# A change to a kernel

A Trainium2 kernel in raw Bass. Each change is traced through the code before it is run; then its result is given, and at the end why.

## The inputs

From the reference program:

~~~python
D_MODEL = 1024
BATCH = 1
SEQ = 256
DEPTH = 4
CHUNK = 64
N_MIXERS = 3
N_RET = (DEPTH + 2) // 3
N_CONV = (DEPTH + 1) // 3
N_SB = DEPTH // 3
RET_HEADS = 4
RET_DK = D_MODEL // RET_HEADS
RET_DV = 2 * D_MODEL // RET_HEADS
ROPE_BASE = 10000.0
CONV_WIDTH = 31
SB_HEADS = 16
SB_DH = D_MODEL // SB_HEADS
SB_BLOCK = 128
D_FF = 4 * D_MODEL
EPS = 1e-6
DEPTH_2 = 2
CONV_WIDTH_2 = D_MODEL
CONV_K = 3
POOL_WIDTH = D_MODEL
POOL_GROUPS = 4
POOL_WINDOWS = (2, 4, 8, 16)
N_HEADS = 16
N_KV_HEADS = 4
HEAD_DIM = D_MODEL // N_HEADS
WINDOW = 128
BLOCK = 128
N_BUCKETS = 32
MAX_DISTANCE = 128
N_BRANCHES = 3
D_FF_2 = -(-8 * D_MODEL // (3 * 256)) * 256
NEG_INF = -1e30
Q_WIDTH = N_HEADS * HEAD_DIM
KV_WIDTH = N_KV_HEADS * HEAD_DIM
IN_SIZES = (CONV_WIDTH_2, CONV_WIDTH_2, CONV_WIDTH_2, POOL_WIDTH, Q_WIDTH, KV_WIDTH, KV_WIDTH,
            D_MODEL, D_MODEL, D_MODEL)
IN_TOTAL = sum(IN_SIZES)
_drawn_inputs = setup_inputs
def setup_inputs(seed=0):
    out = dict(first_inputs(seed))
    for name, value in second_inputs(seed + 1).items():
        if name != "x":
            out[name + "_2"] = value
    return out
def setup_inputs(seed=0):
    import zlib
    import numpy as np
    out = dict(_drawn_inputs(seed))
    spreads = {}
    factors = {'ret_gn_b': 4.958,
     'conv_pw1_b': 7.506,
     'conv_dw_b': 3.756,
     'conv_ln_w': 3.452,
     'conv_ln_b': 7.954,
     'conv_pw2_b': 4.692,
     'sb_q_norm': 8.0,
     'sb_k_norm': 8.0,
     'pool_scale_2': 5.308,
     'attn_sink_2': 8.0,
     'g_ffn_2': 3.052,
     'g_final_2': 8.071,
     'rel_bias_2': 3.796}
    for name, (base, spread) in spreads.items():
        noise = np.random.default_rng([zlib.crc32(name.encode()), seed]).standard_normal(out[name].shape)
        drawn = base * np.exp(spread * noise) if base else spread * noise
        out[name] = __import__('jax').numpy.asarray(drawn.astype(out[name].dtype))
    for name, factor in factors.items():
        out[name] = (out[name] * factor).astype(out[name].dtype)
    return out
~~~

## The kernel

This version passes the check below. Parts that the changes do not touch are left out, as marked.

~~~python
import numpy as np
import concourse.bass as bass
from concourse import mybir
F32 = mybir.dt.float32
F32R = mybir.dt.float32r
ALU = mybir.AluOpType
WITH_SQRT, WITH_EXP_AND_LN = 3, 6
ACT = mybir.ActivationFunctionType
AX = mybir.AxisListType
P = 128
D = 1024
SEQ = 256
KT = D // P
UNIT = 4096
EPS = 1e-6
NEG = -1e30
RET_HEADS, RET_DK, RET_DV, CHUNK = 4, 256, 512, 64
SB_HEADS, SB_DH = 16, 64
TAPS = 31
# ... lines 20 to 35 left out
def constant_tables():
# ... lines 37 to 42 left out
    seen = s // CHUNK <= t // CHUNK
# ... lines 44 to 51 left out
    before = s < t
# ... lines 53 to 71 left out
def ffn_order(n):
    order = [("A", 0)]
# ... lines 74 to 83 left out
    def cols(w, first, second=None):
        second = first + 256 if second is None else second
        unit(rows_on_partitions(w[:, first:first + 256]), rows_on_partitions(w[:, second:second + 256]))
    def tokens(w, first, second=None):
# ... lines 88 to 175 left out
class Place:
# ... lines 177 to 188 left out
        self.seen = {}
# ... lines 190 to 192 left out
    def add(self, per, times):
# ... lines 194 to 204 left out
    def due(self, name, n=1):
        assert self.it is None
        self.seen[name] = self.seen.get(name, 0) + n
        return self.seen[name]
def repeat(engine, S, count, per, body):
    before = S.counts()
    with engine.Fori(0, count) as it:
        S.it, S.per = it, per
        body()
    S.it = None
# ... lines 215 to 228 left out
def build_program(nc, stream, columns, x_in, rows, tables, rel_bias, bias_rows, scratch, out):
# ... lines 230 to 235 left out
    with ctx:
        def sb(name, shape, dt=F32):
            return ctx.enter_context(nc.sbuf_tensor(name, shape, dt))
        def sem(name):
            return ctx.enter_context(nc.semaphore(name))
# ... lines 241 to 243 left out
        x = sb("x", [P, 2, D])
        act_hi = sb("act_hi", [P, KT, SEQ], F32R)
        act_lo = sb("act_lo", [P, KT, SEQ], F32R)
        hid_hi = sb("hid_hi", [P, KT, SEQ], F32R)
        hid_lo = sb("hid_lo", [P, KT, SEQ], F32R)
        val = sb("val", [P, 2, 1024])
        gate = sb("gate", [P, 2, 1024])
        cols = sb("cols", [P, n_cols])
        ident = sb("ident", [P, P])
        small = sb("small", [P, 128])
        work = sb("work", [P, 16384])
        xs = work[:, 8192:10240].rearrange("p (a d) -> p a d", a=2)
        ss, rinv, rstd = small[:, 0:16], small[:, 16:32], small[:, 32:48]
        top = small[:, 48:56].rearrange("p (b g) -> p b g", b=2)
        neg_top = small[:, 56:64].rearrange("p (b g) -> p b g", b=2)
        sum_exp = small[:, 64:72].rearrange("p (b g) -> p b g", b=2)
        sink_arg = small[:, 72:80].rearrange("p (b g) -> p b g", b=2)
        sink_exp = small[:, 80:88].rearrange("p (b g) -> p b g", b=2)
        stats = small[:, 88:100].rearrange("p (a n) -> p a n", a=2)
        mean_var = small[:, 100:104].rearrange("p (a n) -> p a n", a=2)
        acc = ctx.enter_context(nc.psum_tensor("acc", [P, 2, D], F32))
# ... lines 265 to 269 left out
        pair_full = sem("pair_full")
# ... lines 271 to 274 left out
        value_ready = sem("value_ready")
        act_hi_done = sem("act_hi_done")
        act_lo_done = sem("act_lo_done")
        acc_half = sem("acc_half")
        x_ready = sem("x_ready")
        ss_ready = sem("ss_ready")
        rinv_ready = sem("rinv_ready")
        rstd_ready = sem("rstd_ready")
        first_copied = sem("first_copied")
        diag_ready = sem("diag_ready")
        xs_ready = sem("xs_ready")
        qk_ready = sem("qk_ready")
        scores_ready = sem("scores_ready")
# ... lines 288 to 293 stand in the diff
        softplus_ready = sem("softplus_ready")
        logw_ready = sem("logw_ready")
        weights_ready = sem("weights_ready")
        max_ready = sem("max_ready")
        exp_ready = sem("exp_ready")
        z_full = sem("z_full")
        z_drained = sem("z_drained")
        turned_full = sem("turned_full")
        turned_drained = sem("turned_drained")
        out_full = sem("out_full")
        out_drained = sem("out_drained")
        opened = sem("opened")
        bias_product = sem("bias_product")
        bias_vec = sem("bias_vec")
        vec = sem("vec")
# ... lines 309 to 321 left out
        def place_of(u, piece):
            return slice(piece * UNIT // 2, piece * UNIT // 2 + widths[u] // 2)
# ... lines 324 to 327 left out
        def four(s):
            return slice(4 * s, 4 * s + 4)
        def tiles(ap, t=SEQ):
            return ap.rearrange("p (k t) -> p k t", t=t)
        R_Q, R_K = tiles(work[:, 0:2048]), tiles(work[:, 2048:4096])
        R_DECAY = work[:, 4096:5632].rearrange("p (h t) -> p h t", h=RET_HEADS)
        R_COS, R_SIN = (work[:, a:a + 256].rearrange("p (a d) -> p a d", a=2) for a in (5632, 5888))
        R_GAIN = work[:, 6144:6656].rearrange("p (g d) -> p g d", g=2)
        R_V = work[:, 10240:12288].rearrange("p (b a d) -> p b a d", b=2, a=2)
        R_SG = work[:, 8192:10240].rearrange("p (b a d) -> p b a d", b=2, a=2)
        R_S = work[:, 7680:8064]
        R_GN = work[:, 12288:13312].rearrange("p (g d) -> p g d", g=2)
        R_N = work[:, 13312:14336].rearrange("p (a d) -> p a d", a=2)
        R_T = work[:, 14336:15360].rearrange("p (a d) -> p a d", a=2)
# ... lines 342 to 348 stand in the diff
        C_B = work[:, 6784:7808]
        C_PE_TILES = (3, 5, 7)
        C_SPACE = [(work, 10240, 48), (work, 4352, 16), (work, 7808, 19),
                   (val[:].rearrange("p b n -> p (b n)"), 0, 10)]
        C_DIAG = [region[:, a + P * i:a + P * (i + 1)] for region, a, n in C_SPACE for i in range(n)]
        S_QA, S_QB, S_K = (tiles(work[:, a:a + 2048]) for a in (0, 2048, 4096))
        S_V = work[:, 6144:8192].rearrange("p (a d) -> p a d", a=2)
        S_MASK, S_BOUND = work[:, 14336:14720], work[:, 14720:15104]
        S_TRI, S_ONES = work[:, 15104:15232], work[:, 15232:15360]
        S_GAIN = work[:, 15360:15488].rearrange("p (g d) -> p g d", g=2)
        S_Z, S_L = (work[:, a:a + 3072].rearrange("p (b h t) -> p b h t", b=4, h=2) for a in (8192, 11264))
        H_MERGED = work[:, 0:2048].rearrange("p (i n) -> p i n", i=2)
        H_UP = work[:, 2048:4096].rearrange("p (a d) -> p a d", a=2)
        H_CV = tiles(work[:, 4096:6144])
        H_U = tiles(work[:, 6144:7176], SEQ + 2)
        H_Q = tiles(work[:, 7176:9224])
        H_K = tiles(work[:, 9224:9736])
        H_V = work[:, 9736:10248].rearrange("p (a d) -> p a d", a=2)
        H_S = [work[:, a:a + 1024].rearrange("p (g t) -> p g t", t=SEQ) for a in (10248, 11272)]
# ... lines 368 to 380 left out
        def _(sp):
            S = Place()
            def load():
# ... lines 384 to 386 left out
                for piece in range(2):
                    rows_n = P * n // D
                    row = S.at(S.row, "row")
                    src = stream[row:row + rows_n, :] if S.it is None else stream[bass.ds(row, rows_n), :]
                    if n > D:
                        src = src.rearrange("(p a) n -> p (a n)", p=P)
                    sp.dma_start(raw[slot][:, place_of(S.u, piece)], src).then_inc(arrived[slot][piece], 16)
# ... lines 394 to 408 left out
            sp.dma_start(ident[:], tables["identity"]).then_inc(loaded, 16)
# ... lines 410 to 423 left out
        def _(pool):
            S = Place()
            def fetch(dst, src, done=table):
                pool.dma_start(dst, src).then_inc(done, 16)
            def row_of(src):
                return src.partition_broadcast(P)
            def zero(ap, value=0.0):
                pool.memset(ap, value).then_inc(zeroed, 1)
                pool.wait_ge(zeroed, S.due("zeroed"))
            def region_free():
                pool.wait_ge(released, S.due("released"))
# ... lines 435 to 456 left out
            def diagonals(n):
                for m in range(TAPS):
                    nc.gpsimd.tensor_scalar(C_DIAG[TAPS * n + m], ident[:], colv("dw_w", KT * m + C_PE_TILES[n]), None,
                                            ALU.mult).then_inc(diag_ready, 1)
# ... lines 461 to 466 left out
            for part in range(4):
                hs = slice(4 * part, 4 * part + 4)
                pool.dma_start(scratch[hs], bias_rows[hs].unsqueeze(1).broadcast_to([4, P, 512])).then_inc(stored, 16)
# ... lines 470 to 514 left out
        def _(pe):
            S = Place()
            mm, tr = nc.tensor.matmul, nc.tensor.transpose
# ... lines 518 to 524 left out
            def open_pair():
                if S.p >= 2:
                    pe.wait_ge(drained[S.p % 2], S.at(S.p // 2, "p", 1, 2))
                S.p += 1
                return pair[(S.p - 1) % 2]
# ... lines 530 to 534 left out
            def await_drained(p):
                pe.wait_ge(drained[p % 2], p // 2 + 1)
# ... lines 537 to 573 left out
            def turn_half(a):
                o = halves[a]
                pe.wait_ge(xs_ready, S.due("xs_ready"))
                for k in range(KT):
                    last = tr(o[:, P * k:P * (k + 1)], xs[:, a, P * k:P * (k + 1)], ident[:])
                last.then_inc(pair_full, 1)
# ... lines 580 to 606 left out
            def turn_first():
                pe.wait_ge(first_copied, S.due("first_copied"))
                transpose_into(halves[0], xs[:, 0, :].rearrange("p (a d) -> p a d", a=2))
            def unit_r(a_hi, a_lo, at, k_n, first, final):
                def add(a, n, i, h, l):
# ... lines 612 to 640 left out
            def transpose_into(o, src):
# ... lines 642 to 644 left out
                last.then_inc(pair_full, 1)
            def mlp(chunks, k_n):
                def mul_b(first, final):
                    await_chunks(1)
                    unit_r(hid_hi, hid_lo, 4 * ((S.c - 1) % 2), k_n, first, final)
                def step(first):
                    unit_f(middle=turn_first if first else None)
                    mul_b(first, False)
                mlp_walk(pe, S, chunks, {"u": 4, "p": 2, "c": 2}, lambda: first_unit("F"), step, lambda: mul_b(False, True))
            def retention(with_bias):
                uses = []
                for i in range(4):
                    if i == 0:
                        first_unit("T")
                    else:
                        if i == 3 and with_bias:
                            pe.wait_ge(table, 16 * TABLES_BIAS)
                            pe.wait_ge(zeroed, 2)
                            mm(acc[:, 0, 0:512], B_REL, B_HOT, start=True, stop=True).then_inc(bias_product, 1)
                        unit_t()
                        pe.wait_ge(qk_ready, S.due("qk_ready"))
                        uses.append(transposes(R_ROT))
                for h in range(RET_HEADS + 1):
# ... lines 668 to 670 left out
                    if h == 0:
                        pe.wait_ge(qk_ready, S.due("qk_ready"))
                        uses.append(transposes(R_ROT))
                        for use in uses:
                            await_drained(use)
                    else:
                        pe.wait_ge(gated_ready, S.due("gated_ready"))
                        transposes(R_N)
                    if h < RET_HEADS:
                        o = open_pair()
                        for s in range(2):
                            to, frm = (slice(0, SEQ), slice(0, SEQ)) if s == 0 else (slice(SEQ, SEQ + P), slice(P, SEQ))
                            for f in (2 * h, 2 * h + 1):
                                last = mm(o[:, to], R_K[:, f, s * P:(s + 1) * P], R_Q[:, f, frm],
                                          start=f == 2 * h, stop=f == 2 * h + 1)
                        last.then_inc(pair_full, 1)
                        s_use = S.p - 1
                        unit_t()
                        await_drained(v_use)
                        await_drained(s_use)
                        o = open_pair()
                        mm(o[:, 0:512], R_S[:, 0:P], R_V[:, h % 2, 0, :], start=True, stop=True)
                        mm(o[:, 512:1024], R_S[:, P:2 * P], R_V[:, h % 2, 0, :], start=True, stop=False)
                        mm(o[:, 512:1024], R_S[:, 2 * P:3 * P], R_V[:, h % 2, 1, :], start=False, stop=True
                           ).then_inc(pair_full, 1)
                    if h > 0:
# ... lines 697 to 734 stand in the diff
                    unit_r(act_hi, act_lo, 4 * i, 4, i == 0, i == 1)
            def stick_breaking():
                def z(j):
                    o = open_ring()
                    for i, q in enumerate((S_QA, S_QB)):
                        mm(o[:, 512 * i:512 * i + SEQ], S_K[:, j, 0:P], q[:, j, :], start=True, stop=True)
                        last = mm(o[:, 512 * i + SEQ:512 * i + SEQ + P], S_K[:, j, P:SEQ], q[:, j, P:SEQ],
                                  start=True, stop=True)
                    last.then_inc(ring_full, 1)
                uses = []
                for i in range(6):
                    if i == 0:
                        first_unit("T")
                    else:
                        unit_t()
                    if 1 <= i <= 4:
                        pe.wait_ge(qk_ready, S.due("qk_ready"))
                        uses.append(transposes(val[:, (i - 1) % 2, :].rearrange("p (a d) -> p a d", a=2)))
                    if i >= 4:
                        uses.append(S.p - 1 if i == 5 else S.p - 2)
                    if i == 4:
                        pe.wait_ge(zeroed, ZEROED_SB)
                        await_drained(uses[0])
                        await_drained(uses[2])
# ... lines 759 to 761 left out
                for use in uses:
                    await_drained(use)
                def suffix_sums(j):
                    pe.wait_ge(scores_ready, S.due("scores_ready"))
                    o = open_pair()
                    for i in range(2):
                        m, b = S_L[:, j % 4, i, :], 512 * i
                        mm(o[:, b:b + SEQ], S_TRI, m[:, 0:SEQ], start=True, stop=False)
                        mm(o[:, b + P:b + SEQ], S_ONES, m[:, SEQ:SEQ + P], start=False, stop=True)
                        last = mm(o[:, b + SEQ:b + SEQ + P], S_TRI, m[:, SEQ:SEQ + P], start=True, stop=True)
                    last.then_inc(pair_full, 1)
                def outputs(j):
                    pe.wait_ge(weights_ready, S.due("weights_ready"))
                    o = open_pair()
                    for i in range(2):
                        w, b = S_Z[:, j % 4, i, :], 512 * i
                        mm(o[:, b:b + SEQ], S_V[:, 0, P * j:P * j + P], w[:, 0:SEQ], start=True, stop=False)
                        last = mm(o[:, b + P:b + SEQ], S_V[:, 1, P * j:P * j + P], w[:, SEQ:SEQ + P],
                                  start=False, stop=True)
                    last.then_inc(pair_full, 1)
# ... lines 782 to 792 left out
            def hybrid(layer):
# ... lines 794 to 808 left out
                def z(j):
                    if j == 0:
                        for use in qkv:
                            await_drained(use)
# ... lines 813 to 821 left out
                def turn(j, outs):
                    pe.wait_ge(scores_ready, S.due("scores_ready"))
# ... lines 824 to 867 left out
                for use in up:
                    await_drained(use)
                for i in range(2):
# ... lines 871 to 875 left out
                    last.then_inc(pair_full, 1)
# ... lines 877 to 914 left out
        def _(act):
            S = Place()
            run = nc.scalar.activation
            def split_piece(v, piece):
# ... lines 919 to 922 left out
                run(w_hi[slot][:, part], raw[slot][:, part], ACT.Copy).then_inc(hi_done, 1)
# ... lines 924 to 932 left out
            def use(by_unit=True):
                S.p += 1
                S.f += 0 if by_unit else 1
                slot = (S.p - 1) % 2
                return pair[slot], drained[slot], slot
            def await_pair():
                act.wait_ge(pair_full, S.f)
            def result(first=False):
# ... lines 941 to 943 left out
                run(xs[:, 0, :].rearrange("p (a d) -> p a d", a=2), acc[:, :, 0:512], ACT.Copy).then_inc(first_copied, 1)
                ahead(S.u + 1)
                o, done, slot = use(False)
                await_pair()
                return o, done, slot
            def await_drained(p):
                act.wait_ge(drained[p % 2], S.at(p // 2 + 1, "p", 1, 2))
            def load_table(functions):
                nc.scalar.add_instruction(mybir.InstLoadActFuncSet(
                    act_func_set_id=functions, name=nc.get_next_instruction_name(),
                    engine=mybir.EngineType.Activation, ins=[], outs=[]))
            def link(ins):
                ins.then_inc(sca, 1)
                act.wait_ge(sca, S.due("sca"))
            def round_chunk(dst, src=None):
                if src is None:
                    n = dst.shape[1] * dst.shape[2]
                    src = tiles(val[:, S.c % 2, 0:n])
                run(dst, src, ACT.Copy).then_inc(act_hi_done, 1)
# ... lines 963 to 966 left out
            def roots(n):
                act.wait_ge(rinv_ready, S.due("rinv_ready"))
                run(rstd[:, 0:n], rinv[:, 0:n], ACT.Sqrt).then_inc(rstd_ready, 1)
            def norm_half(a, first=False):
                if first:
                    act.wait_ge(x_in_place[a], 16)
                else:
                    act.wait_ge(x_ready, S.due("x_ready"))
                run(xs[:, a, :], x[:, a, :], ACT.Square, scale=D ** -0.5,
                    accum_out=ss[:, a:a + 1]).then_inc(ss_ready, 1)
                act.wait_ge(rinv_ready, S.due("rinv_ready"))
                run(rstd[:, a:a + 1], rinv[:, a:a + 1], ACT.Sqrt).then_inc(rstd_ready, 1)
            def norm(first=False, row=False, roots_loaded=True):
# ... lines 980 to 983 left out
                for a in range(2):
# ... lines 985 to 992 left out
                    for g in range(2):
                        if g == 1:
                            await_drained(S.p - 1)
# ... lines 996 to 1016 left out
            def mlp2():
                def make(ahead_too):
# ... lines 1019 to 1022 left out
                    await_drained(S.p - 1)
# ... lines 1024 to 1030 left out
            def retention():
                def rotate_evac(i):
                    o, done, _ = use(False)
                    await_pair()
                    dst = (R_Q, R_K)[i // 2][:, four(i % 2), :]
                    run(dst, tiles(o[:]), ACT.Copy, scale=1.0 if i < 2 else RET_DK ** -0.5).then_inc(done, 1)
                for i in range(4):
                    next_unit()
                    o, done, slot = use()
                    run(xs[:, i % 2, :], o[:], ACT.Copy).then_inc(done, 1)
                    await_drained(S.p - 1)
# ... lines 1042 to 1049 left out
                for h in range(RET_HEADS + 1):
                    if h < RET_HEADS:
                        next_unit()
                        o, done, _ = use()
                        run(R_V[:, h % 2, :, :], o[:].rearrange("p (a d) -> p a d", a=2), ACT.Copy).then_inc(done, 1)
                    if h == 0:
                        rotate_evac(3)
                    else:
                        o, done, _ = use(False)
                        if h < RET_HEADS:
                            await_drained(S.p - 1)
                            round_chunk(hid())
                        else:
                            await_pair()
                            round_chunk(hid(), tiles(o[:]))
                    if h < RET_HEADS:
                        use(False)
                        next_unit()
                        o, done, _ = use()
# ... lines 1069 to 1075 left out
            def conformer():
                def convolved(n):
                    o, done, _ = use(False)
                    await_pair()
                    k = C_PE_TILES[n]
                    run(C_Y[:, k, :], o[:, 0:SEQ], ACT.Identity, bias=colv("dw_b", k)).then_inc(done, 1)
                for i in range(4):
                    o, done, slot = result(i == 0)
                    if i == 0:
                        act.wait_ge(zeroed, ZEROED_CONV)
                    for t in range(2):
                        run(C_U[:, 2 * i + t, TAPS - 1:UW], o[:, SEQ * t:SEQ * (t + 1)], ACT.Identity,
                            bias=colv("pw1_b", 2 * i + t))
                    for t in range(2):
                        last = run(C_GATE[:, 2 * i + t, :], o[:, 512 + SEQ * t:512 + SEQ * (t + 1)],
                                   ACT.Sigmoid, bias=colv("pw1_b", KT + 2 * i + t))
                    last.then_inc(done, 1)
# ... lines 1093 to 1110 stand in the diff
                    round_chunk(act_hi[:, four(i), :])
                S.u += 2
            def stick_breaking():
                def turned_evac(i):
                    o, done, _ = use(False)
                    await_pair()
                    o = tiles(o[:])
                    if i < 2:
                        run(S_QA[0:64, four(i), :], o[0:64, :, :], ACT.Copy, scale=SB_DH ** -0.5)
                        run(S_QB[64:128, four(i), :], o[64:128, :, :], ACT.Copy, scale=SB_DH ** -0.5).then_inc(done, 1)
                    else:
                        run(S_K[:, four(i % 2), :], o, ACT.Copy).then_inc(done, 1)
                def exp_abs(j):
                    for i in range(2):
# ... lines 1125 to 1128 left out
                        run(S_Z[:, (j + i) % 4, :, :], o, ACT.Copy).then_inc(ring_drained[i], 1)
                    act.wait_ge(ring_drained[1], S.q // 2)
                    for i in range(2):
                        lg = S_L[:, (j + i) % 4, :, :]
                        last = run(lg, lg, ACT.Exp, scale=-1.0)
                    link(last)
                def softplus(j):
                    for i in range(2):
                        lg = S_L[:, (j + i) % 4, :, :]
                        run(lg, lg, ACT.Ln, bias=1.0).then_inc(softplus_ready, 1)
                for i in range(6):
                    if i == 5:
                        ahead(S.u + 1)
                        load_table(WITH_EXP_AND_LN)
# ... lines 1143 to 1146 left out
                    if i < 4:
                        run(xs[:, i % 2, :], o[:], ACT.Copy).then_inc(done, 1)
                        await_drained(S.p - 1)
                        run(gate[:, slot, :], xs[:, i % 2, :], ACT.Square, scale=SB_DH ** -0.5).then_inc(ss_ready, 1)
                    else:
                        run(S_V[:, :, 512 * (i - 4):512 * (i - 3)], o[:].rearrange("p (a d) -> p a d", a=2),
                            ACT.Copy).then_inc(done, 1)
# ... lines 1154 to 1157 left out
                def weights(j):
                    for i in range(2):
                        act.wait_ge(logw_ready, S.due("logw_ready"))
                        w = S_Z[:, (j + i) % 4, :, :]
                        run(w, w, ACT.Exp).then_inc(weights_ready, 1)
                def chunk(i, last_use):
                    await_drained(last_use)
# ... lines 1165 to 1179 left out
            def hybrid(layer):
                base = 8 * layer
                def c_part():
                    o, done, slot = use()
                    run(gate[:, slot, 0:512], o[:, 0:512], ACT.Copy).then_inc(gate_ready, 1)
                def exps(j):
                    b = j % 2
                    act.wait_ge(max_ready, S.due("max_ready"))
# ... lines 1188 to 1190 left out
                    run(sink_exp[:, b, :], sink_arg[:, b, :], ACT.Exp).then_inc(exp_ready, 1)
                def turned(j):
# ... lines 1193 to 1195 left out
                    run(H_PT[:, j % 2, :, :, :], acc[:, 1, :].rearrange("p (h a t) -> p h a t", h=2, a=2),
                        ACT.Copy).then_inc(turned_drained, 1)
# ... lines 1198 to 1200 left out
                for i in range(2):
                    o, done, slot = result(i == 0)
                    run(H_Q[:, four(i), :], tiles(o[:]), ACT.Copy).then_inc(done, 1)
# ... lines 1204 to 1206 left out
                run(H_V, o[:, 512:1024].rearrange("p (a d) -> p a d", a=2), ACT.Copy).then_inc(done, 1)
                for slot in range(14):
                    if slot % 2 == 0 and slot:
# ... lines 1210 to 1212 left out
                        if f < 2:
                            o, done, _ = use()
                            run(H_MERGED[:, f, :], o[:], ACT.Copy).then_inc(done, 1)
                        elif f < 4:
                            o, done, _ = use()
                            run(H_UP[:, :, 512 * (f - 2):512 * (f - 1)], o[:].rearrange("p (a d) -> p a d", a=2),
                                ACT.Copy).then_inc(done, 1)
# ... lines 1220 to 1243 left out
                for i in range(2):
                    use(False)
                    await_drained(S.p - 1)
                    round_chunk(hid_hi[:, four(i), :])
                def sigmoid(dst):
                    next_unit()
                    o, done, slot = use()
                    run(dst, o[:], ACT.Sigmoid).then_inc(done, 1)
# ... lines 1252 to 1259 left out
                for i in range(2):
                    next_unit()
                    use()
                    await_drained(S.p - 1)
# ... lines 1264 to 1292 left out
        def _(dve):
            S = Place()
            tt, ts, stt, copy = (nc.vector.tensor_tensor, nc.vector.tensor_scalar,
                                 nc.vector.scalar_tensor_tensor, nc.vector.tensor_copy)
            def split_piece(v, piece):
                slot, part = v % 2, place_of(v, piece)
                dve.wait_ge(hi_done, S.at(2 * v + 1 + piece, "u", 2))
                tt(w_lo[slot][:, part], raw[slot][:, part], w_hi[slot][:, part].bitcast(F32),
                   ALU.subtract).then_inc(lo_done, 1)
# ... lines 1302 to 1310 left out
            def use(by_unit=True):
                S.p += 1
                S.f += 0 if by_unit else 1
                slot = (S.p - 1) % 2
                return pair[slot], drained[slot], slot
            def result(first=False):
                next_unit()
                if first:
                    ahead(S.u + 1)
                    o, done, slot = use(False)
                    dve.wait_ge(pair_full, S.f)
                    return o, done, slot
                return use()
            def fetch_pair():
                o, done, slot = use(False)
                dve.wait_ge(pair_full, S.f)
                return o, done
            def await_drained(p):
                dve.wait_ge(drained[p % 2], S.at(p // 2 + 1, "p", 1, 2))
            def link(ins):
                ins.then_inc(vec, 1)
                dve.wait_ge(vec, S.due("vec"))
            def rest_chunk(hi, lo, src=None):
                if src is None:
                    n = hi.shape[1] * hi.shape[2]
                    src = tiles(val[:, S.c % 2, 0:n])
                S.c += 1
                dve.wait_ge(act_hi_done, S.at(S.c, "c"))
                tt(lo, src, hi.bitcast(F32), ALU.subtract).then_inc(act_lo_done, 1)
# ... lines 1340 to 1343 left out
            def inverse(dst, src, scale=1.0):
                link(ts(dst, src, scale, EPS, ALU.mult, ALU.add))
                nc.vector.reciprocal(dst, dst).then_inc(rinv_ready, 1)
            def await_roots():
                dve.wait_ge(rstd_ready, S.due("rstd_ready"))
            def release():
                nc.vector.memset(small[:, 120:121], 0.0).then_inc(released, 1)
# ... lines 1351 to 1354 left out
            def residual_half(a):
                if a == 0:
                    dve.wait_ge(acc_half, S.due("acc_half"))
                else:
                    dve.wait_ge(piece_used, 2 * S.u)
                tt(x[:, a, :], acc[:, a, :], x[:, a, :], ALU.add).then_inc(x_ready, 1)
            def inverse_rms(a):
                dve.wait_ge(ss_ready, S.due("ss_ready"))
                inverse(rinv[:, a:a + 1], ss[:, a:a + 1])
            def row_norm_half(a, dst):
                inverse_rms(a)
                if a == 0:
                    dve.wait_ge(row_in, 16 * S.due("row_norms"))
                await_roots()
                stt(dst[:, a, :], x[:, a, :], rstd[:, a:a + 1], ROW, ALU.mult, ALU.mult).then_inc(x_ready, 1)
            def norm(name, add=True, row=False):
# ... lines 1371 to 1375 left out
                for a in range(2):
# ... lines 1377 to 1388 left out
                    await_roots()
                    ts(xs[:, a, :], x[:, a, :], rstd[:, a:a + 1], None, ALU.mult).then_inc(xs_ready, 1)
# ... lines 1391 to 1394 left out
                    for g in range(2):
                        tt(tiles(val[:, g, 512 * a:512 * (a + 1)], P), tiles(o[:, 512 * g:512 * (g + 1)], P),
                           by_tile(name, 4 * g, 4, P), ALU.mult).then_inc(done if g else value_ready, 1)
# ... lines 1398 to 1401 left out
            def mlp1():
                release()
                def make(ahead_too):
                    _, _, slot = result(not ahead_too)
                    await_drained(S.p - 1)
                    S.v += 1
                    tt(val[:, S.c % 2, :], gate[:, slot, :], gate[:, slot, :], ALU.mult).then_inc(value_ready, 1)
# ... lines 1409 to 1417 left out
            def mlp2():
                release()
                def make(ahead_too):
# ... lines 1421 to 1423 left out
                    tt(val[:, S.c % 2, 0:512], o[:, 512:1024], gate[:, slot, 0:512], ALU.mult).then_inc(done, 1)
# ... lines 1425 to 1433 left out
            def retention(layer):
# ... lines 1435 to 1437 left out
                def rotate(i, turned_use):
                    inverse(rinv[:, 0:4], ss[:, 0:4])
                    await_roots()
# ... lines 1441 to 1449 left out
                    if i:
                        await_drained(turned_use)
# ... lines 1452 to 1458 left out
                for i in range(4):
                    next_unit()
                    use()
                    dve.wait_ge(ss_ready, S.due("ss_ready"))
# ... lines 1463 to 1468 left out
                for h in range(RET_HEADS + 1):
# ... lines 1470 to 1474 left out
                    else:
                        o, done = fetch_pair()
                        half = four(S.c % 2)
                        if h < RET_HEADS:
                            copy(val[:, S.c % 2, :], o[:]).then_inc(done, 1)
                            rest_chunk(hid_hi[:, half, :], hid_lo[:, half, :])
                        else:
                            rest_chunk(hid_hi[:, half, :], hid_lo[:, half, :], tiles(o[:]))
                            dve.wait_ge(act_lo_done, S.c)
                            nc.vector.memset(small[:, 122:123], 0.0).then_inc(done, 1)
# ... lines 1485 to 1487 left out
                    if h < RET_HEADS:
                        o, done = fetch_pair()
                        tt(R_S, o[:, 0:SEQ + P], R_DECAY[:, h, :], ALU.mult).then_inc(done, 1)
# ... lines 1491 to 1502 left out
                        await_roots()
                        for a in range(2):
                            last = ts(R_T[:, a, :], o[:, a, :], mean_var[:, a, 0:1], rstd[:, a:a + 1],
                                      ALU.subtract, ALU.mult)
                        last.then_inc(done, 1)
                        await_drained(S.p - 1)
                        if 0 < h < RET_HEADS - 1:
                            ahead(S.u + 1)
                        dve.wait_ge(gn_rows, 32 * S.due("gn_rows"))
                        link(tt(R_T, R_T, R_GN[:, 0:1, :].broadcast_to([P, 2, RET_DV]), ALU.mult))
                        ins = tt(R_T, R_T, R_GN[:, 1:2, :].broadcast_to([P, 2, RET_DV]), ALU.add)
                        link(ins)
                        if h < RET_HEADS - 1:
                            release()
                        await_drained(gate_use)
                        tt(R_N, R_T, R_SG[:, h % 2, :, :], ALU.mult).then_inc(gated_ready, 1)
# ... lines 1519 to 1524 left out
            def conformer(layer):
                def link_late(ins):
                    ins.then_inc(vec, 1)
                    dve.wait_ge(vec, S.due("vec") - 1)
                def convolve(first, second, between={}):
                    for m in range(TAPS):
                        if m in between:
                            between[m]()
                        for k in (first, second):
                            if m == TAPS - 1 and k == second:
                                dve.wait_ge(vec, S.seen["vec"])
                            if m == 0:
                                ins = ts(C_Y[:, k, :], C_U[:, k, 0:SEQ], colv("dw_w", k), colv("dw_b", k),
                                         ALU.mult, ALU.add)
                            else:
                                ins = stt(C_Y[:, k, :], C_U[:, k, m:m + SEQ], colv("dw_w", KT * m + k),
                                          C_Y[:, k, :], ALU.mult, ALU.add)
                            if m < TAPS - 1:
                                link_late(ins)
                            else:
                                ins.then_inc(conv_ready, 1)
                def convolve_one(k):
                    for m in range(TAPS):
                        dst = C_Y[:, k, :] if m % 2 == 0 else C_M
                        src = C_U[:, k, m:m + SEQ]
                        w = colv("dw_w", KT * m + k)
# ... lines 1551 to 1557 stand in the diff
                            link_late(ins)
                        else:
                            link(ins)
                    tt(C_Y[:, k, :], C_Y[:, k, :], C_M, ALU.add).then_inc(conv_ready, 1)
                def gated(i):
                    if i == 0:
                        ahead(S.u + 1)
                        S.u += 1
                        ahead(S.u + 1)
                        use(False)
                    else:
                        ahead(S.u + 1)
                        S.u += 1
                        use()
                    await_drained(S.p - 1)
                    two = slice(2 * i, 2 * i + 2)
                    tt(C_U[:, two, TAPS - 1:UW], C_U[:, two, TAPS - 1:UW], C_GATE[:, two, :],
                       ALU.mult).then_inc(conv_gated, 1)
                    dve.wait_ge(conv_gated, i + 1)
                    if i == 2:
                        use(False)
                gated(0)
                ahead(CONV_FIRST + 2)
# ... lines 1581 to 1611 stand in the diff
                for i in range(2):
                    rows_i = slice(64 * i, 64 * i + 64)
                    last = copy(val[rows_i, S.c % 2, SEQ * (j % 4):SEQ * (j % 4 + 1)], o[rows_i, 512 * i:512 * i + SEQ])
                last.then_inc(done, 1)
            def stick_breaking(layer):
                dve.wait_ge(table, 16 * TABLES_SB)
                def masked(j):
                    dve.wait_ge(softplus_ready, S.due("softplus_ready"))
                    m = S_L[:, j % 4, :, :]
                    link(stt(m, S_Z[:, j % 4, :, :], 0.0, m, ALU.max, ALU.add))
                    tt(m, m, S_MASK.unsqueeze(1).broadcast_to([P, 2, SEQ + P]), ALU.mult).then_inc(scores_ready, 1)
                for i in range(6):
                    if i == 5:
# ... lines 1625 to 1629 left out
                    if i < 4:
                        dve.wait_ge(ss_ready, S.due("ss_ready"))
# ... lines 1632 to 1634 left out
                    if i < 4:
                        def groups(ap):
                            return ap.rearrange("p (g d) -> p g d", d=SB_DH)
                        link(nc.vector.tensor_reduce(ss[:, 0:16], groups(gate[:, slot, :]), AX.X, ALU.add))
                        inverse(rinv[:, 0:16], ss[:, 0:16])
                        await_roots()
                        link(tt(groups(xs[:, i % 2, :]), groups(xs[:, i % 2, :]),
                                rstd[:, 0:16].unsqueeze(2).broadcast_to([P, 16, SB_DH]), ALU.mult))
                        if i >= 2:
                            await_drained(uses[i - 2])
                        tt(groups(val[:, i % 2, :]), groups(xs[:, i % 2, :]),
                           S_GAIN[:, i // 2:i // 2 + 1, :].broadcast_to([P, 16, SB_DH]), ALU.mult).then_inc(qk_ready, 1)
# ... lines 1647 to 1650 left out
                def log_weights(j, p):
                    dve.wait_ge(pair_full, base_f + p - base + 1)
                    m = S_Z[:, j % 4, :, :]
                    tt(m, m, pair[p % 2][:].rearrange("p (h t) -> p h t", h=2)[:, :, 0:SEQ + P],
                       ALU.subtract).then_inc(drained[p % 2], 1)
                    await_drained(p)
                    tt(m, m, S_BOUND.unsqueeze(1).broadcast_to([P, 2, SEQ + P]), ALU.min).then_inc(logw_ready, 1)
                def outputs(j, p):
                    dve.wait_ge(pair_full, base_f + p - base + 1)
# ... lines 1660 to 1677 left out
            def hybrid(layer):
# ... lines 1679 to 1683 left out
                def convolve(i):
# ... lines 1685 to 1688 left out
                    tt(u[:, :, 1:SEQ + 1], tiles(o[:, 512:1024]), tiles(gate[:, slot, 0:512]), ALU.mult).then_inc(done, 1)
                    await_drained(S.p - 1)
                    for m in range(3):
                        for n in range(2):
                            k = 2 * i + n
                            w = colv(f"conv_w{layer}", KT * m + k)
                            src = u[:, n, m:m + SEQ]
                            if m == 0:
                                ins = ts(H_CV[:, k, :], src, w, None, ALU.mult)
                            else:
                                ins = stt(H_CV[:, k, :], src, w, H_CV[:, k, :], ALU.mult, ALU.add)
                        link(ins)
                def scores(j):
                    b = j % 2
                    dve.wait_ge(z_full, base + j + 1)
                    dve.wait_ge(bias_in[b], 32 * S.due(f"bias{b}"))
# ... lines 1705 to 1707 left out
                    dst = H_S[b].rearrange("p (h a) s -> p h a s", a=2)
# ... lines 1709 to 1718 left out
                    tt(sink_arg[:, b, :], H_SINK[:, j, :], neg_top[:, b, :], ALU.add).then_inc(max_ready, 1)
                def probabilities(j):
                    b = j % 2
                    dve.wait_ge(exp_ready, S.due("exp_ready"))
# ... lines 1723 to 1725 left out
                    tt(H_S[b], H_S[b], denom.unsqueeze(2).broadcast_to([P, 4, SEQ]), ALU.mult).then_inc(scores_ready, 1)
                def outputs(j):
                    dve.wait_ge(out_full, base + j + 1)
                    copy(val[:, S.c % 2, SEQ * (j % 4):SEQ * (j % 4 + 1)], acc[:, 1, 0:SEQ]).then_inc(out_drained, 1)
                def gated(i, sig, dst, scale=None):
                    o, done, slot = use()
                    if scale is None:
                        tt(dst, o[:], sig[:, i, :], ALU.mult).then_inc(done, 1)
# ... lines 1734 to 1738 left out
                def add(i, term, done=None):
                    ins = tt(H_MERGED[:, i, :], H_MERGED[:, i, :], term, ALU.add)
                    if done is not None:
                        ins.then_inc(done, 1)
# ... lines 1743 to 1778 left out
                for i in range(2):
                    o, done = fetch_pair()
                    copy(val[:, S.c % 2, :], o[:]).then_inc(done, 1)
# ... lines 1782 to 1787 left out
                for i in range(2):
                    await_drained(sigs[i])
# ... lines 1790 to 1792 left out
                    await_drained(S.p - 1)
# ... lines 1794 to 1798 left out
                for i in range(2):
                    next_unit()
                    o, done, slot = use()
                    tt(tiles(val[:, S.c % 2, :]), tiles(o[:]), H_CV[:, four(i), :], ALU.mult).then_inc(done, 1)
# ... lines 1803 to 1807 left out
                for i in range(2):
                    next_unit()
                    await_drained(sigs[i])
                    gated(i, H_SIGA, gate[:, S.p % 2, :])
                    await_drained(S.p - 1)
# ... lines 1813 to 1816 left out
            nc.vector.memset(small[:, 126:127], 1.0).then_inc(root_primed, 1)
# ... lines 1818 to 1832 left out
def kernel(**inputs):
# ... lines 1834 to 1842 left out
    order = [h for j in range(8) for h in (8 * (j // 4) + j % 4,) * 2 + (8 * (j // 4) + 4 + j % 4,) * 2]
# ... lines 1844 to 1856 left out
~~~

## The check

Each version is built for the chip and then run in the instruction-level simulator with its race detector on. The run must end, and the outputs must be finite and agree with the reference within bounds. A version can fail by a data race, a semaphore race, a deadlock, NaN or inf, wrong values, a read of memory that it has not written, or a refusal by the build. The simulator fills memory that was never written with NaN and refuses most reads of bytes that still belong to an earlier tile. The race detector takes semaphore waits and drains, with what follows from them, as order. Queue order serves between TensorE's matmuls and transposes, except in the row-tile case below; on another engine it does not order a compute instruction's write after an earlier compute instruction's read, whatever the distance. It also counts as data races, when nothing orders them, two engines on one PSUM bank and 32-partition quadrant, reads included; two matmuls from different row tiles of one tiling mode into one bank and quadrant; and two Pool instructions in which different Q7 cores both read or both write the same 16 partitions, the cores being counted from each operand's start partition. A wait on an engine's compute instruction covers its earlier compute instructions. Most reads of SBUF or PSUM bytes last written under another tensor's name are refused, padding included.

## Change 1, to the kernel above

~~~diff
--- before.py
+++ after.py
@@ -288,6 +288,8 @@
         gated_ready = sem("gated_ready")
         conv_ready = sem("conv_ready")
         conv_gated = sem("conv_gated")
+        mean_ready = sem("mean_ready")
+        delta_ready = sem("delta_ready")
         centred = sem("centred")
         squared = sem("squared")
         normed = sem("normed")
@@ -342,7 +344,8 @@
         R_ROT = work[:, 6656:7680].rearrange("p (a d) -> p a d", a=2)
         UW = SEQ + TAPS - 1
         C_U = tiles(work[:, 0:KT * UW], UW)
-        C_Y, C_SQ = tiles(work[:, 2304:4352]), tiles(work[:, 0:2048])
+        C_Y, C_SQ = tiles(work[:, 2304:4352]), tiles(work[:, 10240:12288])
+        C_NEG, C_DELTA, C_DSQ = (val[:, 1, a:a + SEQ] for a in (256, 512, 768))
         C_GATE = tiles(gate[:].rearrange("p b n -> p (b n)"))
         C_MEAN = work[:, 6400:6528]
         C_M = work[:, 6528:6784]
@@ -697,38 +700,45 @@
                         await_chunks(1)
                         unit_r(hid_hi, hid_lo, 4 * ((S.c - 1) % 2), 4, h == 1, h == RET_HEADS)
             def conformer():
-                convolved = {}
                 def convolve(n):
                     k = C_PE_TILES[n]
                     pe.wait_ge(diag_ready, TAPS * (n + 1))
                     pe.wait_ge(conv_gated, k // 2 + 1)
                     o = open_pair()
                     for m in range(TAPS):
-                        last = mm(o[:, 0:SEQ], C_DIAG[TAPS * n + m], C_U[:, k, m:m + SEQ], start=m == 0, stop=m == TAPS - 1)
+                        last = mm(o[:, 0:SEQ], C_DIAG[TAPS * n + m], C_U[:, k, m:m + SEQ], start=m == 0,
+                                  stop=m == TAPS - 1 and n == 0)
+                    if n:
+                        if n == 1:
+                            await_drained(shift_use)
+                        last = mm(o[:, 0:SEQ], ident[:], C_NEG, start=False, stop=True)
                     last.then_inc(pair_full, 1)
-                    convolved[k] = S.p - 1
                 pe.wait_ge(zeroed, ZEROED_CONV)
                 first_unit("F")
                 unit_f(middle=turn_first)
                 unit_f()
                 convolve(0)
                 unit_f()
+                pe.wait_ge(conv_ready, 2)
+                o = open_pair()
+                shift_use = S.p - 1
+                for k in range(2):
+                    last = mm(o[:, 0:SEQ], C_MEAN, C_Y[:, k, :], start=k == 0, stop=k == 1)
+                last.then_inc(pair_full, 1)
                 convolve(1)
                 convolve(2)
                 o = open_pair()
-                order = (0, 1, 2, 4, 3, 5, 6, 7)
+                order = (5, 0, 1, 2, 3, 4, 7, 6)
                 for k in order:
-                    if k in convolved:
-                        await_drained(convolved[k])
-                    else:
-                        pe.wait_ge(conv_ready, S.due("conv_ready"))
+                    if k in (5, 0, 7):
+                        pe.wait_ge(squared, S.due("squared"))
+                    if k == 6:
+                        pe.wait_ge(conv_ready, 5)
                     last = mm(o[:, 0:SEQ], C_MEAN, C_Y[:, k, :], start=k == order[0], stop=k == order[-1])
-                last.then_inc(pair_full, 1)
-                o = open_pair()
-                for k in range(KT):
-                    if k % 4 == 0:
+                    if k == 6:
+                        last.then_inc(mean_ready, 1)
                         pe.wait_ge(squared, S.due("squared"))
-                    last = mm(o[:, 0:SEQ], C_MEAN, C_SQ[:, k, :], start=k == 0, stop=k == KT - 1)
+                    last = mm(o[:, 512:512 + SEQ], C_MEAN, C_SQ[:, k, :], start=k == order[0], stop=k == order[-1])
                 last.then_inc(pair_full, 1)
                 for i in range(2):
                     await_chunks(1)
@@ -1093,18 +1103,33 @@
                     if i == 2:
                         convolved(0)
                 ahead(S.u + 1)
+                o, done, _ = use(False)
+                await_pair()
+                run(C_NEG, o[:, 0:SEQ], ACT.Copy, scale=-D / (2 * P)).then_inc(done, 1)
+                load_table(WITH_EXP_AND_LN)
+                def square(first, n=1):
+                    run(C_SQ[:, first:first + n, :], C_Y[:, first:first + n, :], ACT.Square).then_inc(squared, 1)
                 convolved(1)
+                await_drained(S.p - 1)
+                square(5)
+                act.wait_ge(centred, 1)
+                square(0, 5)
                 convolved(2)
-                for i in range(2):
-                    act.wait_ge(centred, S.due("centred"))
-                    run(C_SQ[:, four(i), :], C_Y[:, four(i), :], ACT.Square).then_inc(squared, 1)
-                use(False)
-                use(False)
+                await_drained(S.p - 1)
+                square(7)
+                act.wait_ge(conv_ready, 5)
+                square(6)
+                o, _, _ = use(False)
+                act.wait_ge(mean_ready, 1)
+                run(C_DELTA, o[:, 0:SEQ], ACT.Copy).then_inc(delta_ready, 1)
+                run(C_DSQ, o[:, 0:SEQ], ACT.Square).then_inc(delta_ready, 1)
                 act.wait_ge(rinv_ready, S.due("rinv_ready"))
-                run(C_M, C_M, ACT.Sqrt).then_inc(rstd_ready, 1)
-                for i in range(2):
-                    act.wait_ge(normed, S.due("normed"))
+                link(run(C_M, C_M, ACT.Ln))
+                run(C_M, C_M, ACT.Exp, scale=-0.5).then_inc(rstd_ready, 1)
+                for i in range(2):
                     for k in range(4 * i, 4 * i + 4):
+                        if k % 2 == 0:
+                            act.wait_ge(normed, S.due("normed"))
                         last = run(val[:, S.c % 2, SEQ * (k % 4):SEQ * (k % 4 + 1)], C_Y[:, k, :], ACT.Silu,
                                    scale=colv("ln_w", k), bias=colv("ln_b", k))
                     link(last)
@@ -1551,7 +1576,7 @@
                         if m == 0:
                             ins = ts(dst, src, w, colv("dw_b", k), ALU.mult, ALU.add)
                         elif m == 1:
-                            ins = ts(dst, src, w, None, ALU.mult)
+                            ins = stt(dst, src, w, C_NEG, ALU.mult, ALU.add)
                         else:
                             ins = stt(dst, src, w, dst, ALU.mult, ALU.add)
                         if m < TAPS - 1:
@@ -1581,31 +1606,41 @@
                 convolve(0, 1, {12: lambda: gated(1), 13: lambda: ahead(CONV_FIRST + 3)})
                 gated(2)
                 convolve(2, 4, {10: lambda: gated(3)})
+                use(False)
+                await_drained(S.p - 3)
+                await_drained(S.p - 1)
+                dve.wait_ge(vec, S.seen["vec"])
+                tt(C_Y[:, 0:5, :], C_Y[:, 0:5, :], C_NEG.unsqueeze(1).broadcast_to([P, 5, SEQ]), ALU.add).then_inc(centred, 1)
                 convolve_one(6)
                 use(False)
                 use(False)
                 o, done = fetch_pair()
-                mean = o[:, 0:SEQ].unsqueeze(1).broadcast_to([P, 4, SEQ])
-                tt(C_Y[:, 0:4, :], C_Y[:, 0:4, :], mean, ALU.subtract).then_inc(centred, 1)
-                tt(C_Y[:, 4:8, :], C_Y[:, 4:8, :], mean, ALU.subtract).then_inc(done, 1)
+                dve.wait_ge(delta_ready, 2)
+                stt(C_M, o[:, 512:512 + SEQ], EPS, C_DSQ, ALU.add, ALU.subtract).then_inc(done, 1)
                 await_drained(S.p - 1)
-                release_centred()
+                release_variance()
+                def delta_off(i):
+                    link(tt(C_Y[:, four(i), :], C_Y[:, four(i), :], C_DELTA.unsqueeze(1).broadcast_to([P, 4, SEQ]),
+                            ALU.subtract))
+                def scaled(n):
+                    two = slice(2 * n, 2 * n + 2)
+                    tt(C_Y[:, two, :], C_Y[:, two, :], C_M.unsqueeze(1).broadcast_to([P, 2, SEQ]),
+                       ALU.mult).then_inc(normed, 1)
+                delta_off(0)
+                await_roots()
+                scaled(0)
+                scaled(1)
+                delta_off(1)
+                scaled(2)
+                scaled(3)
                 ahead(CONV_FIRST + 4)
-                o, done = fetch_pair()
-                ts(C_M, o[:, 0:SEQ], EPS, None, ALU.add).then_inc(done, 1)
-                await_drained(S.p - 1)
-                nc.vector.reciprocal(C_M, C_M).then_inc(rinv_ready, 1)
-                await_roots()
-                for i in range(2):
-                    tt(C_Y[:, four(i), :], C_Y[:, four(i), :], C_M.unsqueeze(1).broadcast_to([P, 4, SEQ]),
-                       ALU.mult).then_inc(normed, 1)
                 for i in range(2):
                     rest_chunk(act_hi[:, four(i), :], act_lo[:, four(i), :])
                 ahead(CONV_FIRST + 5)
                 S.u += 2
                 add_bias(C_B)
-            def release_centred():
-                nc.vector.memset(small[:, 121:122], 0.0).then_inc(centred, 1)
+            def release_variance():
+                nc.vector.memset(small[:, 121:122], 0.0).then_inc(rinv_ready, 1)
             def split_heads(ap, i):
                 return slice(64 * i, 64 * i + 64)
             def head_outputs(o, done, j):
~~~

### Trace

1. The hunks in order.
- Semaphores `mean_ready` and `delta_ready` are added.
- `C_SQ` moves to `work[:, 10240:12288]`. `C_NEG`, `C_DELTA` and `C_DSQ` take `val[:, 1, 256:1024]`.
- PE: `convolve` adds an identity matmul of `C_NEG` for n = 1, 2. A shift pair of tiles 0 and 1 is inserted. Mean and square sums share one pair, in bank 0 and bank 1.
- ACT: the shift is drained into `C_NEG`, squares are taken for tile 5, tiles 0 to 4, tile 7 and tile 6, `C_DELTA` and `C_DSQ` are formed, the root becomes Ln then Exp, and `normed` is waited per two tiles.
- DVE `convolve_one`: tap 1 adds `C_NEG`.
- DVE tail: a centring `tt` over `C_Y[:, 0:5, :]`, variance from bank 1, `delta_off`, `scaled`, and `release_variance` on `rinv_ready`.

2. Space. Does `C_NEG` sit on a diagonal? `C_SPACE` takes ten tiles of flat `val`, columns 0 to 1279, and `val[:, 1, 256]` is flat 1280, so there is no overlap. `C_SQ` covers diagonals 0 to 15, which only `convolve(0)` reads (0 to 30). The first `square(5)` follows `convolved(1)`, whose pair comes after `convolve(0)` on the PE. That closes.

3. Pair counts. Old: four gated results, three convolutions, mean, variance, nine in all. New: four results, convolution 0, shift, convolutions 1 and 2, joint statistics, nine again. Relative numbers are c0 = 3, g3 = 4, shift = 5, c1 = 6, c2 = 7, statistics = 8. On DVE the gated calls with the extra `use(False)` at i = 2 give five uses, and the new `use(False)` makes six. So `await_drained(S.p - 3)` means c0 and `await_drained(S.p - 1)` means the shift. Two further uses and `fetch_pair` reach 8. ACT and PE agree.

4. The shift value. `scale=-D / (2 * P)` is -4. If `C_MEAN` holds 1/1024 (its fill is left out), two tiles yield a sum over 256 channels divided by 1024, and times -4 this is minus their mean. Tiles 5 and 7 get it through the identity matmul, tile 6 through tap 1, and tiles 0 to 4 through the new `tt`. All eight tiles are shifted once.

5. Semaphore values. `squared` rises at tile 5, tiles 0 to 4, tile 7 and tile 6. The PE waits with 1 before 5, 2 before 0, 3 before 7, and 4 before the square sum of 6. `conv_ready` is 2 after `convolve(0, 1)`, 4 after `convolve(2, 4)` and 5 after tile 6, and the PE and ACT waits use 2 and 5. `normed` rises four times, met at k = 0, 2, 4, 6. No cycle appears: the shift pair needs only `conv_ready` 2, and convolution 1 needs the shift drained by ACT.

6. PSUM. Is ACT reading the mean while the PE writes squares? `mean_ready` comes on the last bank 0 matmul, and the PE then writes only `o[:, 512:512 + SEQ]`, the other 2 KiB bank. DVE reads bank 1 after `pair_full`. This closes.

7. Operands of the centring `tt`, the first new DVE read. It reads and writes `C_Y[:, 0:5, :]`.
- Tiles 0 and 1: `await_drained(S.p - 1)` follows the ACT drain, which follows the PE reads, which followed `conv_ready` 2. Both the DVE writes and the PE reads are complete.
- Tile 3: ACT writes it in `convolved(0)`, and that instruction increments `drained` for c0, which is waited.
- `C_NEG`: written by the ACT instruction that drains the shift, also covered.
- Tiles 2 and 4: these come from `convolve(2, 4, ...)`, immediately before on DVE.

8. Are tiles 2 and 4 complete? In `convolve`, at m = 30 the branch is `ins.then_inc(conv_ready, 1)`, not `link_late`. The order is: `stt` for tile 2 (conv_ready 3), `dve.wait_ge(vec, S.seen["vec"])`, `stt` for tile 4 (conv_ready 4). Then come the new waits for c0 and the shift, another `dve.wait_ge(vec, S.seen["vec"])`, and the `tt`. The last `vec` increment belongs to m = 29 for tile 4, so the second `vec` wait repeats the one already met and says nothing about the m = 30 writes.

9. Could the pair waits bring that order indirectly? The shift on the PE waits for `conv_ready` 2 only. ACT's `convolved(0)` waits for convolution 0's pair. The printed ACT path up to the shift drain waits for pairs and for no `conv_ready` value above 2. `gated(3)` runs at m = 10, before the final taps. PE and ACT can both finish the shift while DVE is still in the second `convolve`. Nothing waited for therefore follows `conv_ready` 3 or 4.

10. Does DVE queue order serve? The Trainium skill's VectorE page says the DRAIN does not make a same-engine read-after-write safe, and that a following op can read the writer's tail stale. The `stt` of tile 4 directly precedes the `tt`, with no engine instruction between. The check takes semaphore waits and drains as order and grants queue order to TensorE only. So the `tt` reads, and overwrites, `C_Y[:, 4, :]`, and likewise tile 2, with no order after the writing `stt`.

11. Remaining places, briefly. `convolve_one(6)` touches tile 6 and `C_M`, and its last taps are linked. The final `tt` on tile 6 reaches the PE and ACT through `conv_ready` 5. `C_M` is rewritten from the variance after `pair_full`, which follows `conv_ready` 5, so its earlier readers are done. `release_variance` comes after `await_drained` on that write, and ACT's Ln waits for `rinv_ready`. Ln is linked before Exp. `delta_off` is linked before `scaled`.

12. Does the Silu output strike `C_DELTA`? It writes `val[:, S.c % 2]`. An even count at entry puts i = 0 in slot 0. Slot 1 is then written only after the third `normed`, which follows the linked `delta_off(1)`. Retention gives four chunks; the norm and MLP counts are partly left out, so parity is not fully shown, and it does not decide the verdict.

13. Weighing. Arithmetic, counts and banks come out consistent. The certain fault is the DVE centring `tt` on tiles 2 and 4, where the semaphore waited is `vec` while the writers signal `conv_ready`. It holds on every schedule since no chain covers it. The forecast is a reported data race on `C_Y` between two VectorE instructions.

Verdict before the run: it fails with a data race (chance of passing: 7 in 100).

### Result

The version failed with a data race.

~~~text
RaceCondition: Single-core race (core 0)
READ(work) without proper synchronization with prior op WRITE(work) which is DVE instruction #373, but this READ is only synchronized with DVE instructions through #372.
Prior Instruction I-15549 : DVE TensorScalarPtr wait:S[vec]>=165 out=[dt.float32@work_set+2816:[[16384, 128], [1, 256]]] in=[dt.float32@work_set+602:[[16384, 128], [1, 256]], dt.float32@cols_set+354:[[448, 128], [1, 1]], dt.float32@work_set+2816:[[16384, 128], [1, 256]]] op0=AluOpType.mult reverse0=False op1=AluOpType.add reverse1=False apply_transpose=False is_tensor_scalar_addr=False is_scalar_tensor_tensor=True is_tensor_tensor_scan=False negate_second_output=False  update:S[conv_ready]++1
Current Instruction I-15555 : DVE TensorTensor wait:S[vec]>=166 out=[dt.float32@work_set+2304:[[16384, 128], [1, 1280]]] in=[dt.float32@work_set+2304:[[16384, 128], [1, 1280]], dt.float32@val_set+1280:[[2048, 128], [0, 5], [1, 256]]] op=AluOpType.add  update:S[centred]++1
~~~

## Trying a fix

Steps 7 to 10 found this fault. Instruction #373, writing work+2816 (tile 2, m = 30), signals `conv_ready`; the centring read at work+2304 waits only for `vec` 166, reaching #372. Tile 4's last tap has the same gap. The repair must await `conv_ready` 4.

~~~diff
--- before.py
+++ after.py
@@ -1610,5 +1610,5 @@
                 await_drained(S.p - 3)
                 await_drained(S.p - 1)
-                dve.wait_ge(vec, S.seen["vec"])
+                dve.wait_ge(conv_ready, 4)
                 tt(C_Y[:, 0:5, :], C_Y[:, 0:5, :], C_NEG.unsqueeze(1).broadcast_to([P, 5, SEQ]), ALU.add).then_inc(centred, 1)
                 convolve_one(6)
~~~

The two calls of `convolve` raise `conv_ready` to 4 before the centring `tt`, so the wait covers the last taps of tiles 2 and 4. The fifth increment comes later on the same engine, so neither a deadlock nor a semaphore race should follow. What remains is a fault hidden behind this one: the parity of `S.c`, which decides whether the first Silu output strikes `C_DELTA`, or a left-out wait or table load. The rest appears consistent, so a pass is likely. Chance of passing: 87 in 100.

The patched version passed the check.

The run confirms that the wait for `conv_ready` 4 closes the reported race, and that the version then meets the check; it was not run on a chip. The patch cures the fault: it counts the last taps of tiles 0, 1, 2 and 4, and gives up no part of the change. The `vec` wait it replaces had already been met. The printed lines show no other place to mend, and the doubts in the forecast did not materialise.

## Why change 1 failed

The deciding rule is the checker's: on an engine other than TensorE, a read after a write needs a semaphore wait or a drain. Before the change, the subtraction followed `fetch_pair()`, and the PE filled that pair only after waiting for the `conv_ready` increments.

The Trainium skill's VectorE page also denies that DRAIN makes a same-engine read-after-write safe. Its measured cases are narrower: an intervening op removed the staleness, and tile 4 is the last fifth of this read. Harm on a chip is therefore unclear; not run.

The trace in hindsight. The verdict before the run was right, and so was its kind of failure. Step 8 decided it, because the m = 30 taps signal `conv_ready` and not `vec`. Step 9 closed the indirect route through the shift pair. The message names tile 2, while step 10 put tile 4 first; both were exposed. Recounted, the pairs 0 to 8, the scale -4, the flat column 1280, `squared` 1 to 4 and `conv_ready` 2, 4 and 5 all hold. Step 4 rested on the left-out fill of `C_MEAN`, and step 12 on left-out chunk counts. The patched version keeps the operands of both and passed, so in the simulator these doubts are settled.

To carry over. When a new VectorE instruction reads what a loop on the same engine wrote, check which semaphore the loop's last iteration increments. A wait that counts only the increments of the earlier iterations does not cover it.
